# Padding tensors added to the SBUF layout ahead of the weight-split, activation and branch-output buffers

A Trainium2 kernel in raw Bass, reviewed for correctness before it was run.

## The reference

~~~python
import jax, jax.numpy as jnp
from jax import lax
import numpy as np
D_MODEL = 1024
BATCH = 1
SEQ = 512
DEPTH = 1
N_MEM = 256
POOL_WIDTH = D_MODEL
POOL_WINDOWS = (2, 4, 8, 16)
POOL_GROUPS = len(POOL_WINDOWS)
POOL_GROUP_DIM = POOL_WIDTH // POOL_GROUPS
LRU_WIDTH = D_MODEL
LRU_HEADS = 8
LRU_HEAD_DIM = LRU_WIDTH // LRU_HEADS
LRU_CONV = 4
LRU_C = 8.0
SCONV_WIDTH = D_MODEL
SCONV_K = 3
N_BRANCH = 3
SPLIT_POINTS = (POOL_WIDTH,
                POOL_WIDTH + LRU_WIDTH,
                POOL_WIDTH + LRU_WIDTH + SCONV_WIDTH,
                POOL_WIDTH + LRU_WIDTH + 2 * SCONV_WIDTH,
                POOL_WIDTH + LRU_WIDTH + 3 * SCONV_WIDTH)
IN_COLS = POOL_WIDTH + LRU_WIDTH + 3 * SCONV_WIDTH + N_BRANCH * D_MODEL
X_HEADS = 4
X_HEAD_DIM = D_MODEL // X_HEADS
D_FF = -(-8 * D_MODEL // (3 * 256)) * 256
ALPHA = (2 * DEPTH) ** 0.25
BETA = (8 * DEPTH) ** -0.25
LN_EPS = 1e-5
kernel_name = "hybrid_pool_rglru_shortconv_deepnorm"
def layer_norm(x, g, b):
    xf = x.astype(jnp.float32)
    mu = jnp.mean(xf, axis=-1, keepdims=True)
    var = jnp.mean(jnp.square(xf - mu), axis=-1, keepdims=True)
    y = (xf - mu) * lax.rsqrt(var + LN_EPS)
    return (y * g.astype(jnp.float32) + b.astype(jnp.float32)).astype(x.dtype)
def causal_depthwise_conv(u, w):
    k, c = w.shape
    return lax.conv_general_dilated(
        u, w[:, None, :].astype(u.dtype), window_strides=(1,),
        padding=((k - 1, 0),), dimension_numbers=("NWC", "WIO", "NWC"),
        feature_group_count=c)
def multiscale_pool(u, pool_w, pool_scale):
    bsz, s, _ = u.shape
    uf = u.astype(jnp.float32)
    cs = jnp.cumsum(uf, axis=1)
    count = jnp.arange(1, s + 1, dtype=jnp.float32)[None, :, None]
    outs = []
    for g, win in enumerate(POOL_WINDOWS):
        sl = slice(g * POOL_GROUP_DIM, (g + 1) * POOL_GROUP_DIM)
        c = cs[..., sl]
        lag = jnp.pad(c, ((0, 0), (win, 0), (0, 0)))[:, :s]
        outs.append((c - lag) / jnp.minimum(count, float(win)) - uf[..., sl])
    p = jnp.stack(outs, axis=2).astype(u.dtype)
    y = jnp.einsum("bsgc,gcd->bsgd", p, pool_w).reshape(bsz, s, POOL_WIDTH)
    return y * pool_scale
def rg_lru(u, conv_w, conv_b, w_r, b_r, w_i, b_i, lam):
    v = causal_depthwise_conv(u, conv_w) + conv_b
    bsz, s, _ = v.shape
    vh = v.reshape(bsz, s, LRU_HEADS, LRU_HEAD_DIM)
    r = jax.nn.sigmoid(jnp.einsum("bshc,hcd->bshd", vh, w_r).reshape(bsz, s, LRU_WIDTH) + b_r)
    i = jax.nn.sigmoid(jnp.einsum("bshc,hcd->bshd", vh, w_i).reshape(bsz, s, LRU_WIDTH) + b_i)
    log_a = -LRU_C * r.astype(jnp.float32) * jax.nn.softplus(-lam.astype(jnp.float32))
    a = jnp.exp(log_a)
    bterm = jnp.sqrt(-jnp.expm1(2.0 * log_a)) * (i * v).astype(jnp.float32)
    def combine(left, right):
        a1, b1 = left
        a2, b2 = right
        return a1 * a2, a2 * b1 + b2
    _, h = lax.associative_scan(combine, (a, bterm), axis=1)
    return h.astype(u.dtype)
def gated_short_conv(b_gate, c_gate, h, conv_w, w_out):
    return (b_gate * causal_depthwise_conv(c_gate * h, conv_w)) @ w_out
def hybrid_mixer(x, w_in, b_in, pool_w, pool_scale, lru_conv_w, lru_conv_b,
                 lru_w_r, lru_b_r, lru_w_i, lru_b_i, lru_lambda, lru_w_out,
                 sconv_w, sconv_w_out, w_mix_out):
    bsz, s, _ = x.shape
    z = x @ w_in + b_in
    z_pool, z_lru, z_b, z_c, z_h, z_gate = jnp.split(z, SPLIT_POINTS, axis=-1)
    y_pool = multiscale_pool(z_pool, pool_w, pool_scale)
    y_lru = rg_lru(z_lru, lru_conv_w, lru_conv_b, lru_w_r, lru_b_r,
                   lru_w_i, lru_b_i, lru_lambda) @ lru_w_out
    y_conv = gated_short_conv(z_b, z_c, z_h, sconv_w, sconv_w_out)
    gates = jax.nn.sigmoid(z_gate).reshape(bsz, s, N_BRANCH, D_MODEL)
    merged = (gates[:, :, 0] * y_pool + gates[:, :, 1] * y_lru
              + gates[:, :, 2] * y_conv)
    return merged @ w_mix_out
def memory_cross_attention(x, mem, w_q, w_k, w_v, w_o):
    bsz, s, _ = x.shape
    m = mem.shape[1]
    q = (x @ w_q).reshape(bsz, s, X_HEADS, X_HEAD_DIM)
    k = (mem @ w_k).reshape(bsz, m, X_HEADS, X_HEAD_DIM)
    v = (mem @ w_v).reshape(bsz, m, X_HEADS, X_HEAD_DIM)
    scores = jnp.einsum("bshd,bmhd->bhsm", q, k).astype(jnp.float32) * (X_HEAD_DIM ** -0.5)
    p = jax.nn.softmax(scores, axis=-1).astype(x.dtype)
    o = jnp.einsum("bhsm,bmhd->bshd", p, v).reshape(bsz, s, D_MODEL)
    return o @ w_o
def swiglu(x, w_gate, w_up, w_down):
    return (jax.nn.silu(x @ w_gate) * (x @ w_up)) @ w_down
def setup_inputs(seed: int = 0) -> dict:
    key = jax.random.key(seed)
    ks = jax.random.split(key, 28)
    def nrm(k, shape, scale):
        return jax.random.normal(k, shape, jnp.float32) * scale
    a0 = jax.random.uniform(ks[12], (DEPTH, LRU_WIDTH), jnp.float32, 0.9, 0.999)
    sig = a0 ** (1.0 / LRU_C)
    lru_lambda = jnp.log(sig) - jnp.log1p(-sig)
    return {
        "x": nrm(ks[0], (BATCH, SEQ, D_MODEL), 1.0),
        "mem": nrm(ks[1], (BATCH, N_MEM, D_MODEL), 1.0),
        "w_in": nrm(ks[2], (DEPTH, D_MODEL, IN_COLS), D_MODEL ** -0.5),
        "b_in": nrm(ks[3], (DEPTH, IN_COLS), 0.02),
        "pool_w": nrm(ks[4], (DEPTH, POOL_GROUPS, POOL_GROUP_DIM, POOL_GROUP_DIM), POOL_GROUP_DIM ** -0.5),
        "pool_scale": 1.0 + nrm(ks[5], (DEPTH, POOL_WIDTH), 0.1),
        "lru_conv_w": nrm(ks[6], (DEPTH, LRU_CONV, LRU_WIDTH), LRU_CONV ** -0.5),
        "lru_conv_b": nrm(ks[7], (DEPTH, LRU_WIDTH), 0.02),
        "lru_w_r": nrm(ks[8], (DEPTH, LRU_HEADS, LRU_HEAD_DIM, LRU_HEAD_DIM), LRU_HEAD_DIM ** -0.5),
        "lru_b_r": nrm(ks[9], (DEPTH, LRU_WIDTH), 0.02),
        "lru_w_i": nrm(ks[10], (DEPTH, LRU_HEADS, LRU_HEAD_DIM, LRU_HEAD_DIM), LRU_HEAD_DIM ** -0.5),
        "lru_b_i": nrm(ks[11], (DEPTH, LRU_WIDTH), 0.02),
        "lru_lambda": lru_lambda,
        "lru_w_out": nrm(ks[13], (DEPTH, LRU_WIDTH, D_MODEL), LRU_WIDTH ** -0.5),
        "sconv_w": nrm(ks[14], (DEPTH, SCONV_K, SCONV_WIDTH), SCONV_K ** -0.5),
        "sconv_w_out": nrm(ks[15], (DEPTH, SCONV_WIDTH, D_MODEL), SCONV_WIDTH ** -0.5),
        "w_mix_out": nrm(ks[16], (DEPTH, D_MODEL, D_MODEL), BETA * D_MODEL ** -0.5),
        "xa_w_q": nrm(ks[17], (DEPTH, D_MODEL, D_MODEL), D_MODEL ** -0.5),
        "xa_w_k": nrm(ks[18], (DEPTH, D_MODEL, D_MODEL), D_MODEL ** -0.5),
        "xa_w_v": nrm(ks[19], (DEPTH, D_MODEL, D_MODEL), BETA * D_MODEL ** -0.5),
        "xa_w_o": nrm(ks[20], (DEPTH, D_MODEL, D_MODEL), BETA * D_MODEL ** -0.5),
        "ffn_w_gate": nrm(ks[21], (DEPTH, D_MODEL, D_FF), D_MODEL ** -0.5),
        "ffn_w_up": nrm(ks[22], (DEPTH, D_MODEL, D_FF), D_MODEL ** -0.5),
        "ffn_w_down": nrm(ks[23], (DEPTH, D_FF, D_MODEL), BETA * D_FF ** -0.5),
        "ln_g": 1.0 + nrm(ks[24], (DEPTH, 3, D_MODEL), 0.05),
        "ln_b": nrm(ks[25], (DEPTH, 3, D_MODEL), 0.02),
    }
def reference(x, mem, w_in, b_in, pool_w, pool_scale, lru_conv_w, lru_conv_b,
              lru_w_r, lru_b_r, lru_w_i, lru_b_i, lru_lambda, lru_w_out,
              sconv_w, sconv_w_out, w_mix_out, xa_w_q, xa_w_k, xa_w_v, xa_w_o,
              ffn_w_gate, ffn_w_up, ffn_w_down, ln_g, ln_b):
    for l in range(DEPTH):
        mix = hybrid_mixer(x, w_in[l], b_in[l], pool_w[l], pool_scale[l],
                           lru_conv_w[l], lru_conv_b[l], lru_w_r[l], lru_b_r[l],
                           lru_w_i[l], lru_b_i[l], lru_lambda[l], lru_w_out[l],
                           sconv_w[l], sconv_w_out[l], w_mix_out[l])
        x = layer_norm(ALPHA * x + mix, ln_g[l, 0], ln_b[l, 0])
        xa = memory_cross_attention(x, mem, xa_w_q[l], xa_w_k[l], xa_w_v[l], xa_w_o[l])
        x = layer_norm(ALPHA * x + xa, ln_g[l, 1], ln_b[l, 1])
        ff = swiglu(x, ffn_w_gate[l], ffn_w_up[l], ffn_w_down[l])
        x = layer_norm(ALPHA * x + ff, ln_g[l, 2], ln_b[l, 2])
    return x
_drawn_inputs = setup_inputs
def setup_inputs(seed=0):
    import zlib
    import numpy as np
    out = dict(_drawn_inputs(seed))
    spreads = {}
    factors = {'lru_b_r': 64.0, 'lru_b_i': 50.336}
    for name, (base, spread) in spreads.items():
        noise = np.random.default_rng([zlib.crc32(name.encode()), seed]).standard_normal(out[name].shape)
        drawn = base * np.exp(spread * noise) if base else spread * noise
        out[name] = __import__('jax').numpy.asarray(drawn.astype(out[name].dtype))
    for name, factor in factors.items():
        out[name] = (out[name] * factor).astype(out[name].dtype)
    return out
~~~

## The kernel before

This version passed the check below.

Parts that the change does not touch are left out, as marked.

~~~python
from contextlib import ExitStack
import concourse.bass as bass
from concourse import mybir
ALU = mybir.AluOpType
ACT = mybir.ActivationFunctionType
AX = mybir.AxisListType
F32 = mybir.dt.float32
F32R = mybir.dt.float32r
P = 128
SPLIT_SLOTS = 4
RAW_SLOTS = 2
LOOKAHEAD = SPLIT_SLOTS - 1
LN_EPS = 1e-5
POOL_WINDOWS = (2, 4, 8, 16)
POOL_PAD = max(POOL_WINDOWS)
LRU_TAPS = 4
SCONV_TAPS = 3
TINY = 2.0 ** -100
(B_POOL, B_LRU, B_B, B_C, B_H, B_GATE0, B_GATE1, B_GATE2, POOL_SCALE, LRU_W0, LRU_W1, LRU_W2, LRU_W3,
 LRU_B, RATE_R_B, RATE_I_B, LAMBDA, SC_W0, SC_W1, SC_W2, DECAY, DECAY_EXP) = range(22)
class Signal:
    def __init__(self, sem, credit=0):
        self.sem, self.credit = sem, credit
    def done(self, n):
        return n + (1 + self.credit)
def hybrid_layer(nc, x, mem, w_in, b_in, pool_w, pool_scale, lru_conv_w, lru_conv_b, lru_w_r, lru_b_r,
                 lru_w_i, lru_b_i, lru_lambda, lru_w_out, sconv_w, sconv_w_out, w_mix_out, xa_w_q,
                 xa_w_k, xa_w_v, xa_w_o, ffn_w_gate, ffn_w_up, ffn_w_down, ln_g, ln_b, out):
    _, SEQ, D = x.shape
    M = mem.shape[1]
    FF = ffn_w_gate.shape[2]
    DEPTH = w_in.shape[0]
    ALPHA = (2 * DEPTH) ** 0.25
    KT = D // P
    TT = SEQ // P
    MT = M // P
    HT = FF // P
    HEADS = 4
    HD = D // HEADS
    SCORE_SCALE = float(HD) ** -0.5
    GROUPS = len(POOL_WINDOWS)
    COLS = 2048 // KT
    HALF = D // 2
    assert DEPTH == 1 and SEQ == 512 and COLS == 256 and HD == 256 and D == 1024
    A_BODY, B_BODY, F_BODY, G_BODY = 12, 20, 4, 4
    A_ITERS, B_ITERS, F_ITERS = GROUPS, KT // 4, HT // 2
    HEAD_STEPS = 6
    A0 = 0
    B0 = A0 + A_BODY * A_ITERS
    C0 = B0 + B_BODY * B_ITERS
    D0 = C0 + KT
    E0 = D0 + HEAD_STEPS * HEADS
    F0 = E0 + KT
    G0 = F0 + F_BODY * F_ITERS
    G_ITERS = (HT - 6) // G_BODY
    G_TAIL = HT - G_ITERS * G_BODY
    STEPS = G0 + HT
    POOL_STEPS = (0, 1, 2, 3)
    S_UNIT = 3
    with ExitStack() as ctx:
        def sb(name, shape, dt=F32, where=ctx):
            return where.enter_context(nc.sbuf_tensor(name, shape, dt))
        def signal(name, credit=0):
            return Signal(ctx.enter_context(nc.semaphore(name)), credit)
        ident = sb("ident", [P, P])
        par = sb("par", [P, DECAY_EXP + 1, KT])
        corr = sb("corr", [P, GROUPS, POOL_PAD])
        inv_win = sb("inv_win", [P, GROUPS])
        cur_b = sb("cur_b", [P, 3, 4])
        sums = sb("sums", [P, TT, 2])
        neg_mean = sb("neg_mean", [P, TT])
        squares = sb("squares", [P, TT])
        dev = sb("dev", [P, TT])
        eps = sb("eps", [P, 1])
        rstd = sb("rstd", [P, TT])
        row_max = sb("row_max", [P, TT])
        neg_max = sb("neg_max", [P, TT])
        row_sum = sb("row_sum", [P, TT])
        inv_sum = sb("inv_sum", [P, TT])
        sb("to_2k", [P, 8])
        xT_h = sb("xT_h", [P, KT, SEQ], F32R)
        xT_l = sb("xT_l", [P, KT, SEQ], F32R)
        raw = sb("raw", [P, RAW_SLOTS, 2048])
        wh = sb("wh", [P, SPLIT_SLOTS, 1024], F32R)
        wl = sb("wl", [P, SPLIT_SLOTS, 1024], F32R)
        act32 = sb("act32", [P, KT, SEQ])
        with ExitStack() as scope:
            lru_h = sb("lru_h", [P, KT, SEQ], F32R, scope)
            lru_l = sb("lru_l", [P, KT, SEQ], F32R, scope)
            cnv_h = sb("cnv_h", [P, KT, SEQ], F32R, scope)
            cnv_l = sb("cnv_l", [P, KT, SEQ], F32R, scope)
        with ExitStack() as scope:
            sb("lru_first", [P, KT - 2, SEQ], F32, scope)
            u1 = sb("u1", [P, POOL_PAD + SEQ], F32, scope)
            sb("to_cnv_h", [P, (2 * KT + KT - 2) * SEQ - (KT - 2) * SEQ - (POOL_PAD + SEQ)], F32, scope)
            ra1 = sb("ra1", [P, 2, SEQ], F32, scope)
            sb("cnv_first", [P, KT - 2, SEQ], F32, scope)
            si1 = sb("si1", [P, 2, SEQ], F32, scope)
        st_h = sb("st_h", [P, SPLIT_SLOTS, SEQ], F32R)
        st_l = sb("st_l", [P, SPLIT_SLOTS, SEQ], F32R)
        gb = sb("gb", [P, 2, D])
        xnat = sb("xnat", [P, TT, D])
        kT_h = sb("kT_h", [P, 2, M], F32R)
        kT_l = sb("kT_l", [P, 2, M], F32R)
        v_h = sb("v_h", [P, 2, MT, HD], F32R)
        v_l = sb("v_l", [P, 2, MT, HD], F32R)
        qT_h = sb("qT_h", [P, 2, SEQ], F32R)
        qT_l = sb("qT_l", [P, 2, SEQ], F32R)
        probs = sb("probs", [P, TT, M])
        silu = probs[:].rearrange("p t m -> p (t m)").rearrange("p (l s) -> p l s", l=2)
        scaled = probs[:].rearrange("p t m -> p (t m)")
        with ExitStack() as scope:
            p_h = sb("p_h", [P, 2, SEQ], F32R, scope)
            p_l = sb("p_l", [P, 2, SEQ], F32R, scope)
            vr_h = sb("vr_h", [P, 2, SEQ], F32R, scope)
            vr_l = sb("vr_l", [P, 2, SEQ], F32R, scope)
            u = (sb("u", [P, POOL_PAD + SEQ], F32, scope)[:], u1[:])
            ws = (sb("ws", [P, SEQ], F32, scope)[:], act32[:, KT - 1, :])
            zl = sb("zl", [P, LRU_TAPS - 1 + SEQ], F32, scope)
            v = sb("v", [P, 2, SEQ], F32, scope)
            c = sb("c", [P, 2, SEQ], F32, scope)
            ch = sb("ch", [P, SCONV_TAPS - 1 + SEQ], F32, scope)
            o = sb("o", [P, 2, SEQ], F32, scope)
            rt = (sb("rt", [P, SEQ], F32, scope)[:], ra1[:, 0, :])
            ae = (sb("ae", [P, SEQ], F32, scope)[:], ra1[:, 1, :])
            sq = (sb("sq", [P, SEQ], F32, scope)[:], si1[:, 0, :])
            ig = (sb("ig", [P, SEQ], F32, scope)[:], si1[:, 1, :])
        with ExitStack() as scope:
            gates = sb("gates", [P, 3, 2, SEQ], F32, scope)
            memT_h = sb("memT_h", [P, KT, M], F32R, scope)
            memT_l = sb("memT_l", [P, KT, M], F32R, scope)
            mem_nat = sb("mem_nat", [P, MT, D], F32, scope)
            pT_h = sb("pT_h", [P, MT, SEQ], F32R, scope)
            pT_l = sb("pT_l", [P, MT, SEQ], F32R, scope)
        with ExitStack() as scope:
            rows = sb("rows", [P, 2, P], F32, scope)
            tok1 = sb("tok1", [P, POOL_PAD], F32, scope)
        hidden = sb("hidden", [P, HT, SEQ])
        sb("past_ig", [P, 32])
        cur = sb("cur", [P, DECAY_EXP + 1, 2])
        soft = sb("soft", [P, 8, KT])
        ps = ctx.enter_context(nc.psum_tensor("ps", [P, 8, 512], F32))
        x_in = [ctx.enter_context(nc.semaphore(f"x_in{t}")) for t in range(TT)]
        rows_in = ctx.enter_context(nc.semaphore("rows_in"))
        rows_in_act = ctx.enter_context(nc.semaphore("rows_in_act"))
        first_in = ctx.enter_context(nc.semaphore("first_in"))
        raw_in = [ctx.enter_context(nc.semaphore(f"raw_in{n}")) for n in range(RAW_SLOTS)]
        small_in = ctx.enter_context(nc.semaphore("small_in"))
        mem_in = ctx.enter_context(nc.semaphore("mem_in"))
        res_in = ctx.enter_context(nc.semaphore("res_in"))
        gb_in = ctx.enter_context(nc.semaphore("gb_in"))
        stored = ctx.enter_context(nc.semaphore("stored"))
        consts = signal("consts")
        ident_set = signal("ident_set")
        iv_done = signal("iv_done", 2)
        weights_used = signal("weights_used", SPLIT_SLOTS)
        par_full = signal("par_full")
        xt_full = signal("xt_full")
        tok_full = signal("tok_full")
        scores_full = signal("scores_full")
        q_first = signal("q_first")
        pT_full = signal("pT_full")
        pv_full = signal("pv_full")
        w_hi = signal("w_hi")
        xt_hi = signal("xt_hi")
        soft_exp = signal("soft_exp")
        zl_full = signal("zl_full")
        v_tap0 = signal("v_tap0")
        vr_hi = signal("vr_hi")
        u_full = signal("u_full")
        p_hi = signal("p_hi", 2)
        c_full = signal("c_full")
        r_full = signal("r_full")
        i_full = signal("i_full", 2)
        t_full = signal("t_full")
        e_full = signal("e_full")
        sq_full = signal("sq_full")
        o_tap0 = signal("o_tap0")
        gate_full = signal("gate_full", 3)
        st_hi = signal("st_hi")
        squares_done = signal("squares_done")
        dev_full = signal("dev_full")
        kT_hi = signal("kT_hi")
        v_hi = signal("v_hi")
        q_hi = signal("q_hi")
        exp_done = signal("exp_done")
        pT_hi = signal("pT_hi")
        silu_full = signal("silu_full", 1)
        w_lo = signal("w_lo", SPLIT_SLOTS)
        xt_lo = signal("xt_lo")
        par_done = signal("par_done")
        pads = signal("pads")
        corr_step = signal("corr_step")
        soft_step = signal("soft_step")
        cur_set = signal("cur_set")
        cur_b_set = signal("cur_b_set")
        conv_step = signal("conv_step", 1)
        pool_step = signal("pool_step", 4)
        vr_lo = signal("vr_lo")
        p_lo = signal("p_lo", 1)
        ypool = signal("ypool")
        lru_step = signal("lru_step", 1)
        sconv_step = signal("sconv_step", 6)
        out_step = signal("out_step", 4)
        merge_step = signal("merge_step", 7)
        st_lo = signal("st_lo")
        res_done = signal("res_done")
        ln_step = signal("ln_step")
        kT_lo = signal("kT_lo")
        v_lo = signal("v_lo")
        q_lo = signal("q_lo")
        max_step = signal("max_step")
        norm_step = signal("norm_step")
        pT_lo = signal("pT_lo")
        ot_full = signal("ot_full")
        h_full = signal("h_full", 1)
        CONV, POOL, LRU, SCONV, OUT, LN = 3, 3, 8, 3, 3, 4
        def merge_at(pair, step, l):
            return pair * 10 + 2 * step + l
        def cols(w, first):
            return w[0].rearrange("(k p) n -> p k n", p=P)[:, :, bass.ds(first, COLS)]
        def k_rows(w, first):
            return w[0].rearrange("(k p) n -> p k n", p=P)[:, bass.ds(first, 2), :]
        LOADS = {"A": (0, 0, 3, 2), "B": (12, 8, 5, 5), "C": (22, 18, 0, 0), "D": (24, 20, 0, 0),
                 "E": (30, 26, 0, 0), "F": (32, 28, 1, 1), "G": (43, 39, 1, 1)}
        FIRST = {"A": A0, "B": B0, "C": C0, "D": D0, "E": E0, "F": F0, "G": G0}
        BODY = {"A": A_BODY, "B": B_BODY, "C": 0, "D": 0, "E": 0, "F": F_BODY, "G": G_BODY}
        def wait_raw(eng, phase, it, unit):
            per_body = BODY[phase] // 2
            if per_body and unit >= per_body:
                it, unit = it + 1, unit - per_body
            n = unit // 2 if not (phase == "A" and unit > S_UNIT) else (unit - unit % 2) // 2 - unit % 2
            before, each = LOADS[phase][unit % 2], LOADS[phase][2 + unit % 2]
            eng.wait_ge(raw_in[unit % 2], 16 * (it * each + (before + n + 1)))
        def step_no(phase, it, s):
            return it * BODY[phase] + (FIRST[phase] + s)
        def is_small(phase, s):
            return phase == "A" and s % A_BODY // 2 == S_UNIT
        def raw_part(phase, s):
            r, half = s // 2 % RAW_SLOTS, s % 2
            size = 512 if is_small(phase, s) else 1024
            return raw[:, r, half * size:(half + 1) * size], size
        def param_rows():
            def tiles(w):
                return w.rearrange("o (t p) -> (o t) p", p=P)
            loads, at = [], 0
            for w in (tiles(b_in), tiles(pool_scale), lru_conv_w[0].rearrange("k (t p) -> (k t) p", p=P),
                      tiles(lru_conv_b), tiles(lru_b_r), tiles(lru_b_i), tiles(lru_lambda),
                      sconv_w[0].rearrange("k (t p) -> (k t) p", p=P)):
                n = w.shape[0]
                loads.append((rows[at % P:at % P + n, at // P, :], w))
                at += n
            return loads
        block = ctx.enter_context(nc.Block())
        @block.sync
        def _(sp):
            def load(phase, it, unit, *copies, sem=None):
                sp.wait_ge(w_lo.sem, w_lo.done(step_no(phase, it, 2 * unit - 3)))
                for dst, src in copies:
                    sp.dma_start(dst, src).then_inc(sem or raw_in[unit % 2], 16)
            def slot(unit):
                return raw[:, unit % RAW_SLOTS, :]
            def col_slot(unit):
                return slot(unit).rearrange("p (k n) -> p k n", k=KT)
            def row_slot(unit):
                return slot(unit).rearrange("p (k n) -> p k n", k=2)
            for t in range(TT):
                sp.dma_start(act32[:].rearrange("p k s -> p (k s)")[:, t * D:(t + 1) * D],
                             x[0, t * P:(t + 1) * P, :]).then_inc(x_in[t], 16)
                if t == 1:
                    sp.dma_start(col_slot(0)[:, 0:KT // 2, :], cols(w_in, D)[:, 0:KT // 2, :]).then_inc(first_in, 16)
                if t == 2:
                    sp.dma_start(col_slot(0)[:, KT // 2:, :], cols(w_in, D)[:, KT // 2:, :]).then_inc(raw_in[0], 16)
            sp.wait_ge(x_in[TT - 1], 16)
            load("A", 0, 1, (col_slot(1), cols(w_in, 0)))
            def rest_of_a(i, c0):
                load("A", i, 2, (col_slot(2), cols(w_in, c0 + 3 * D)))
                load_small(i)
                load("A", i, 4, (col_slot(4), cols(w_in, c0 + 4 * D)))
                load("A", i, 5, (col_slot(5), cols(w_in, c0 + 2 * D)))
            def load_small(i):
                small = slot(3)
                load("A", i, S_UNIT,
                     (small[:, 0:512].rearrange("p (k n) -> p k n", k=2),
                      pool_w[0].rearrange("g (k p) n -> p (g k) n", p=P)[:, bass.ds(i * 2, 2), :]),
                     (small[:, 512:768].rearrange("p (h n) -> p h n", h=2),
                      lru_w_r[0].rearrange("h p n -> p h n")[:, bass.ds(i * 2, 2), :]),
                     (small[:, 768:1024].rearrange("p (h n) -> p h n", h=2),
# ... lines 289 to 1295 left out
_INS = ["x", "mem", "w_in", "b_in", "pool_w", "pool_scale", "lru_conv_w", "lru_conv_b", "lru_w_r", "lru_b_r",
        "lru_w_i", "lru_b_i", "lru_lambda", "lru_w_out", "sconv_w", "sconv_w_out", "w_mix_out", "xa_w_q",
        "xa_w_k", "xa_w_v", "xa_w_o", "ffn_w_gate", "ffn_w_up", "ffn_w_down", "ln_g", "ln_b"]
def kernel(**inputs):
# ... lines 1300 to 1304 left out
    for name in _INS:
        a = np.ascontiguousarray(inputs[name])
        arrays[f"in_{name}"] = a
        args.append(nc.dram_tensor(f"in_{name}", a.shape, mybir.dt.from_np(a.dtype), kind="ExternalInput").ap())
    out = nc.dram_tensor("out", arrays["in_x"].shape, F32, kind="ExternalOutput").ap()
# ... lines 1310 to 1312 left out
~~~

## The change

The change moves the start addresses of the large working buffers by adding unused spacer tensors, in the same way the kernel already uses `to_2k`, `to_cnv_h` and `past_ig`. Two 256-byte spacers go before `wh` and `act32`. A 128-byte spacer goes before the recurrent and short-convolution outputs, inside their own scope. No instruction, wait or loop changes, and the layout still fits in the partition.

~~~diff
--- before.py
+++ after.py
@@ -80,12 +80,15 @@
         sb("to_2k", [P, 8])
         xT_h = sb("xT_h", [P, KT, SEQ], F32R)
         xT_l = sb("xT_l", [P, KT, SEQ], F32R)
         raw = sb("raw", [P, RAW_SLOTS, 2048])
+        sb("to_wh", [P, 64])
         wh = sb("wh", [P, SPLIT_SLOTS, 1024], F32R)
         wl = sb("wl", [P, SPLIT_SLOTS, 1024], F32R)
+        sb("to_act32", [P, 64])
         act32 = sb("act32", [P, KT, SEQ])
         with ExitStack() as scope:
+            sb("to_lru", [P, 32], F32, scope)
             lru_h = sb("lru_h", [P, KT, SEQ], F32R, scope)
             lru_l = sb("lru_l", [P, KT, SEQ], F32R, scope)
             cnv_h = sb("cnv_h", [P, KT, SEQ], F32R, scope)
             cnv_l = sb("cnv_l", [P, KT, SEQ], F32R, scope)
~~~

## The check

The check is the build for the chip, then a run in the instruction-level simulator with its race detector on. The run must end, and the outputs must be finite and agree with the reference within bounds. The ways it can end:

A. it passes
B. a data race: two accesses to the same memory (SBUF, PSUM or DRAM) that nothing orders, a PSUM bank conflict among them
C. a semaphore race: a wait that different increments can meet, or an increment or clear that is not ordered with a wait and can change what the wait sees
D. deadlock or hang: instructions wait on each other for ever, whether the build finds the cycle, the simulator stops, or the run times out
E. NaN or inf turns up in an output or on the way
F. wrong values: finite, but they differ from the reference by more than the check allows
G. a read of memory that was never written or still holds another tile's data, or an access out of bounds
H. the build refuses the kernel: no space, an operand or instruction that the hardware rules do not allow, or a check of the builder such as low-precision accumulation
I. the chip stops the program with an error

## The review, before the run

Only addresses change, so the review is a layout calculation.

**Allocator model.** `scope` tensors are released when the `with` ends, and the next allocation starts at the same address. The existing sizes confirm this with 32-byte rounding. The `p_h`…`ig` scope is 45184 bytes, and `hidden` (45056) plus `past_ig` (128) is exactly that.

**Capacity.** The preamble reaches about 2 KiB (inferred from `to_2k`), and six 16 KiB buffers follow. Then come 512 bytes of new spacers, 64 KiB for `st_h`…`probs`, 45184 bytes for `hidden` and `past_ig`, and 448 for `cur` and `soft`. The total is about 212032 bytes. The Trainium skill's SBUF page gives about 208 KiB usable (212992), so it fits. All starts stay 4-byte aligned.

**`to_wh` and `to_act32`.** Both belong to `ctx`, so everything after them moves together. No overlay changes its relative position. Safe.

**`to_lru`.** This one is opened with `scope`, so it moves only `lru_h`, `lru_l`, `cnv_h` and `cnv_l`, by 32 floats. The next scope (`lru_first`, `u1`, `to_cnv_h`, `ra1`, `cnv_first`, `si1`) still starts at the unshifted base. So do `st_h`…`probs`. Call that base X.

Before the change:
- `u1` at X+12K was the start of `lru_h` tile 6.
- `ra1` at X+44K was `cnv_h` tiles 6 and 7.
- `si1` at X+60K was `cnv_l` tiles 6 and 7.

Those tiles are written only in the last of the four A trips, after the scratch is spent. That made the sharing legal.

After the change:
- `lru_h` tile 5 occupies X+10K+128 to X+12K+128, so its columns 480..511 are `u1[0:32]`.
- `cnv_h` tile 5 columns 480..511 are `rt[1][0:32]`.
- `cnv_l` tile 5 columns 480..511 are `sq[1][0:32]`.
- `cnv_l` tile 7 ends at X+64K+128, so its columns 480..511 are `p_h[:, 0, 0:32]` and later `gates[:, 0, 0, 0:32]`.

**Consequences, trip by trip.** Trip 2 finishes tile 5 of the branch outputs. Trip 3 uses the second scratch set again.
- Writing z_pool into `u1[16:]` replaces `lru_h` tile 5, tokens 496..511.
- The gate work replaces tokens 480..511 of `cnv_h` and `cnv_l` tile 5. Phase B then multiplies those values by `lru_w_out` and `sconv_w_out`.
- The zero pad `u1[0:16]` now shares bytes with `lru_h` tile 5, tokens 480..495. If it is set once, as the `pads` signal suggests, trip 2 overwrites it. The window-16 pool for tile 7 then adds recurrent state into its running sum.

These are order-one errors on one eighth of a contraction, far above fp32 split noise. Every value involved is finite.

**Is it a race first?** Most new overlaps look ordered. The scalar-engine writes of trip 3 should follow trip 3's `conv_step`, because `zl` has one slot for two tiles. That step follows trip 2's vector work in program order. Within a trip, scratch is consumed by the recurrence before the output step writes `cnv_*`; the earlier overlay already relied on this.

The least certain pair is `gates[:, 0, 0, 0:32]` in B's first pair against the last vector write of `cnv_l` tile 7 and the matmul read of it. The gate matmul does not depend on `cnv_l`. An ordering may still come from `cur_b_set`, if the vector engine sets `cur_b` after A, and from PSUM bank reuse. Those lines are not shown.

**Other checks.**
- `st_h`, `gb` and `xnat` over the shifted outputs should be safe if they wait for the end of B's reads.
- `rows` is consumed before A writes `cnv_l`.
- Semaphore counts and PSUM are untouched, so no new deadlock or semaphore race.
- Overlapped bytes have all been written, so no NaN is expected.

**Least trust:** `sb("to_lru", [P, 32], F32, scope)`. It has no counterpart in the overlay scope below it.

Chances: A 6%, B 27%, C 1%, D 1%, E 2%, F 55%, G 5%, H 3%, I 0%.

Forecast: F

## The result

The version read memory that it had not written, or went out of bounds.

~~~text
RuntimeError: Attempt to read data for sbuf tensor u1 (id: 36) accessed memory that's potentially conflicting with
  - lru_h (line 62, 
~~~

## The repair

A later version passed the same check. Against the failing version:

~~~diff
--- before.py
+++ after.py
@@ -80,20 +80,20 @@
         sb("to_2k", [P, 8])
         xT_h = sb("xT_h", [P, KT, SEQ], F32R)
         xT_l = sb("xT_l", [P, KT, SEQ], F32R)
         raw = sb("raw", [P, RAW_SLOTS, 2048])
         sb("to_wh", [P, 64])
         wh = sb("wh", [P, SPLIT_SLOTS, 1024], F32R)
         wl = sb("wl", [P, SPLIT_SLOTS, 1024], F32R)
         sb("to_act32", [P, 64])
         act32 = sb("act32", [P, KT, SEQ])
+        sb("to_lru", [P, 32])
         with ExitStack() as scope:
-            sb("to_lru", [P, 32], F32, scope)
             lru_h = sb("lru_h", [P, KT, SEQ], F32R, scope)
             lru_l = sb("lru_l", [P, KT, SEQ], F32R, scope)
             cnv_h = sb("cnv_h", [P, KT, SEQ], F32R, scope)
             cnv_l = sb("cnv_l", [P, KT, SEQ], F32R, scope)
         with ExitStack() as scope:
             sb("lru_first", [P, KT - 2, SEQ], F32, scope)
             u1 = sb("u1", [P, POOL_PAD + SEQ], F32, scope)
             sb("to_cnv_h", [P, (2 * KT + KT - 2) * SEQ - (KT - 2) * SEQ - (POOL_PAD + SEQ)], F32, scope)
             ra1 = sb("ra1", [P, 2, SEQ], F32, scope)
~~~

## Why

**The fault.** The change opens one spacer inside a scope that other tensors overlay: `sb("to_lru", [P, 32], F32, scope)`. It takes 32 floats, or 128 bytes per partition. It moves `lru_h`, `lru_l`, `cnv_h` and `cnv_l` by 128 bytes and is released with them. The next scope, which holds `lru_first`, `u1`, `to_cnv_h`, `ra1`, `cnv_first` and `si1`, still starts at the base that this spacer does not move, called X here.

**The arithmetic.** One tile of `lru_h` is 512 floats, or 2 KiB.

- `lru_first` is `KT - 2` = 6 tiles, so `u1` starts at X + 12 KiB.
- Before the change `lru_h` tile 6 also started at X + 12 KiB. `u1` has 528 floats, so it covered tile 6 and the first 16 floats of tile 7.
- After the change tile 5 runs from X + 10 KiB + 128 to X + 12 KiB + 128. Its last 32 columns, 480..511, are the same bytes as `u1[0:32]`.

**Why one tile matters.** `load_small` takes `bass.ds(i * 2, 2)` heads of `lru_w_r`, and a head is 128 wide, which is one tile. Each of the four A trips therefore serves two tiles. Tiles 6 and 7 belong to the last trip, counted as trip 3, and tile 5 to trip 2. Of `lru_h`, `u1` in the passing layout shared bytes only with tiles that this count gives to trip 3. After the change it also shares bytes with a tile written one trip earlier, while the scratch is still needed.

**How the message comes about.** Here the simulator refuses a read of bytes that still belong to another tensor. It reports a read through `u1` and names `lru_h` as a conflicting tensor.

The likeliest read is of the pad `u1[0:16]`, which shares bytes with tile 5 columns 480..495. If the pad is set once, as the signal `pads` suggests, trip 2 writes `lru_h` over it and the pool in trip 3 reads it through `u1`. The rest of the overlap, `u1[16:32]`, would be rewritten by trip 3's own pool input before it is read.

A read of `u1` in trip 2 that comes after the tile 5 write would give the same message. The lines that decide between the two are left out, and the message is cut off. Its "line 62" is the `return` inside the helper `sb`, which every `sb` tensor shares, so it does not locate the access.

**The repair.** The single effective change moves the spacer out of the scope: `sb("to_lru", [P, 32])`. It now lives in `ctx`, so X itself moves by 128 bytes. Both overlay scopes start at the new X, and everything allocated after them moves by the same 128 bytes. Every relative overlap is again that of the first passing version.

This is a cure, because the shared bytes between `u1` and tile 5 are gone. It also removes other new overlaps, among them:

- `ra1` with `cnv_h` tile 5.
- `si1` with `cnv_l` tile 5.
- `p_h` and `gates` with the end of `cnv_l` tile 7.

The spacers `to_wh` and `to_act32` were in `ctx` already. They stand unchanged in the version that passed, so they have nothing to do with the fault.

**Not settled.** The exact instruction and trip of the refused read are not shown. Whether the other overlaps would have raised a race or a second refusal is not run.

## On a chip

By the layout arithmetic it would do harm: trip 2's recurrent output would replace the pool's zero pad if that pad is set once, and trip 3's pool input written from `u1[16]` on would replace `lru_h` tile 5, tokens 496..511, before phase B multiplies them. The SBUF page of the Trainium skill describes an operand as a start address with steps and counts, with no notion of which tensor owns the bytes, so finite wrong values with no error are to be expected. This rests on that page and on the shown sizes; the pool and branch code is left out, and it is not run on a chip.

## The review in hindsight

The review named the right line, the right overlap and the right cause, but chose another letter: F at 55%, with G at 5%.

The step that stopped short is "Overlapped bytes have all been written, so no NaN is expected." It covers only the never-written half of G and passes over the other half, a read of bytes that still hold another tensor's data.

The review had already described such a read: "The zero pad `u1[0:16]` now shares bytes with `lru_h` tile 5", then "trip 2 overwrites it", then the pool "adds recurrent state". Followed one step further, that is a read through `u1` of bytes last written through `lru_h`. The simulator stops at a read of that kind, before any output can be compared.

The shown declarations gave reason to expect this. `u1` and `lru_h` are separate tensors over the same bytes, and `u1`, which the spacer does not move, now reaches into a tile finished in an earlier trip. The layout work itself, including the 128-byte shift and the columns 480..511, agrees with the tool's message and with the repair.

## What to carry to other kernels

When several scopes are laid over the same addresses, a spacer in one of them shifts only the tensors opened after it in that scope. Put it ahead of all of them and of whatever is later allocated over or next to the same addresses, and recompute which tile of one tensor lies on which part of the other. Where scratch shares bytes with a result buffer, check in which loop trip each shared tile is written and whether the scratch is still used after it. If a read goes through one SBUF tensor's name to bytes last written through another's, expect the simulator in most cases to refuse that read before any wrong value reaches an output.
